# A change to a kernel

A Trainium2 kernel in raw Bass. Each change is traced through the code before it is run; then its result is given, and at the end why.

## The inputs

From the reference program:

~~~python
D_MODEL = 1024
BATCH = 1
SEQ = 512
DEPTH = 2
DEC_BATCH = 8
DEC_SEQ = 4
PAST_LEN = 2048
PAGE_SIZE = 128
N_MIXERS = 2
N_LRU_LAYERS = (DEPTH + 1) // 2
N_SWA_LAYERS = DEPTH // 2
D_RNN = D_MODEL
LRU_BLOCKS = 8
LRU_BLOCK = D_RNN // LRU_BLOCKS
CONV_W = 4
LRU_C = 8.0
N_HEADS = 16
HEAD_DIM = 64
N_KV_HEADS = 2
GROUP = N_HEADS // N_KV_HEADS
WINDOW = 128
BLK = WINDOW
QKV_DIM = (N_HEADS + 2 * N_KV_HEADS) * HEAD_DIM
D_FF = 4 * D_MODEL
ALPHA = (2.0 * DEPTH) ** 0.25
BETA = (8.0 * DEPTH) ** -0.25
LN_EPS = 1e-5
kernel_name = 'hybrid_rglru_swa_sink_decoder_step'
~~~

The reference program's inputs, by name, type and shape:

~~~text
x_prompt: float32 [1, 512, 1024]
x_sample: float32 [8, 4, 1024]
state_lru_h: float32 [1, 8, 1024]
state_lru_conv: float32 [1, 8, 3, 1024]
cache_swa_k: float32 [1, 8, 128, 2, 64]
cache_swa_v: float32 [1, 8, 128, 2, 64]
lru_w_x: float32 [1, 1024, 1024]
lru_b_x: float32 [1, 1024]
lru_w_y: float32 [1, 1024, 1024]
lru_b_y: float32 [1, 1024]
lru_conv_w: float32 [1, 4, 1024]
lru_conv_b: float32 [1, 1024]
lru_w_ga: float32 [1, 8, 128, 128]
lru_b_ga: float32 [1, 8, 128]
lru_w_gi: float32 [1, 8, 128, 128]
lru_b_gi: float32 [1, 8, 128]
lru_lam: float32 [1, 1024]
lru_w_out: float32 [1, 1024, 1024]
lru_b_out: float32 [1, 1024]
swa_w_qkv: float32 [1, 1024, 1280]
swa_b_qkv: float32 [1, 1280]
swa_sinks: float32 [1, 16]
swa_w_o: float32 [1, 1024, 1024]
swa_b_o: float32 [1, 1024]
mlp_w_up: float32 [2, 1024, 4096]
mlp_w_down: float32 [2, 4096, 1024]
ln1_g: float32 [2, 1024]
ln1_b: float32 [2, 1024]
ln2_g: float32 [2, 1024]
ln2_b: float32 [2, 1024]
~~~

## The kernel

This version passes the check below. Parts that the changes do not touch are left out, as marked.

~~~python
import numpy as np
import concourse.bass as bass
from concourse import mybir
from contextlib import ExitStack
F32 = mybir.dt.float32
F32R = mybir.dt.float32r
ALU = mybir.AluOpType
ACT = mybir.ActivationFunctionType
AX = mybir.AxisListType
D = 1024
SEQ, DEC_B, DEC_T = 512, 8, 4
NS = DEC_B * DEC_T
TOK = SEQ + NS
KT = D // 128
# ... lines 15 to 23 left out
HALF = [(0, 256), (256, TOK - 256)]
HW = TOK - 256
# ... lines 26 to 36 left out
def tile_pos(L, h, m):
    return 16 * L + 8 * h + m
TILES = (0, 1, 2, 4, 5, 6, 3, 7, 8, 12, 9, 16, 13, 10, 14, 11, 15)
DEC = TILES.index(16)
# ... lines 41 to 45 left out
BANKS = 8
def build(nc, xp_t, xs_t, vec, w_y, w_x, w_ga, w_gi, w_out, w_qkv, w_o, w_up, w_down,
          ck_t, cache_k, cache_v, y_t, small, k_p, v_p, k_s, v_s):
    ctx = ExitStack()
    with ctx:
        top = [nc.sbuf_base]
        def place(name, shape, dt, at=None):
            size = int(np.prod(shape[1:])) * 4
            if at is None:
                at = (top[0] + 31) // 32 * 32
                top[0] = at + size
            t = nc.alloc_sbuf_tensor_at(name, shape, dt, offset=at)
            t_at[name] = at
            return t
        t_at = {}
# ... lines 61 to 74 left out
        ones = place("ones", [128, 128], F32)
# ... lines 76 to 82 left out
        th_g = place("th_g", [128, 2, HW], F32)
        decay = place("decay", [128, 2, HW], F32)
        u = place("u", [128, 2, 3 + 256], F32)
        us = place("us", [128, 2, DEC_B, 3 + DEC_T], F32)
# ... lines 87 to 92 stand in the diff
        msq = place("msq", [128, HW], F32, t_at["decay"])
        relu = place("relu", [128, 2, HW], F32, t_at["xc_even"])
        h_sq = place("h_sq", [128, 2, HW], F32, t_at["th_g"])
# ... lines 96 to 98 left out
        h22 = place("h22", [128, 2, HW], F32, t_at["decay"])
# ... lines 100 to 132 left out
        bank = ctx.enter_context(nc.psum_tensor("bank", [128, BANKS, 512], F32))
        def sem(name):
            return ctx.enter_context(nc.semaphore(name))
        s_vec = sem("vec_loaded")
        s_xa = [sem(f"x_half_a_loaded_{k}") for k in range(4)]
        s_xb = sem("x_half_b_loaded")
        s_arrived = [sem(f"slab_arrived_{i}") for i in range(STAGES)]
        s_whi, s_wlo = sem("slab_hi_done"), sem("slab_lo_done")
        s_unit = sem("unit_done")
        s_evA, s_evV = sem("read_by_scalar"), sem("read_by_vector")
        s_xhi, s_xlo, s_res0 = sem("x_hi_done"), sem("x_lo_done"), sem("residual_ready")
        s_const = sem("constants_ready")
        s_sp, s_spe = sem("softplus_in"), sem("softplus_exp")
        s_dv = sem("derived_ready")
        s_halo, s_conv = sem("halo_ready"), sem("conv_done")
        s_xchi, s_xclo = sem("xc_hi_done"), sem("xc_lo_done")
        s_root, s_gated = sem("root_ready"), sem("gated_ready")
        s_scan, s_p = sem("scan_done"), sem("product_ready")
# ... lines 151 to 156 stand in the diff
        s_hhi, s_hsq, s_hlo = sem("hidden_hi"), sem("hidden_sq"), sem("hidden_lo")
        s_tsum = sem("weight_sum_ready")
        s_ssum = sem("token_sum_ready")
        s_scaled = sem("residual_scaled")
        s_shi, s_slo = sem("token_sum_hi_done"), sem("token_sum_lo_done")
        s_cache = sem("cache_loaded")
        s_tok = sem("token_major_transposed")
        s_tokc = sem("token_major_copied")
        s_sc, s_sm, s_max = sem("scores_done"), sem("scores_masked"), sem("max_ready")
        s_exp, s_den, s_nrm = sem("exp_done"), sem("denominators_ready"), sem("probs_normed")
        s_pt, s_pt_read = sem("probs_transposed"), sem("probs_t_copied")
        s_pv, s_ohi, s_olo = sem("values_done"), sem("mixed_hi"), sem("mixed_lo")
        s_rows, s_rowsc = sem("decode_rows_done"), sem("decode_rows_copied")
        s_fin, s_finsq, s_finvar = sem("final_sums_done"), sem("final_mean_squared"), sem("final_variance_ready")
        s_finstd, s_diag, s_finroot = sem("final_deviation_ready"), sem("diagonal_ready"), sem("final_root_spread")
        s_yfin = sem("y_out_vector")
        s_out, s_kept, s_kv_kept = sem("trunk_written"), sem("states_written"), sem("new_keys_values_written")
        s_seqA, s_seqV, s_seqP = sem("scalar_order"), sem("vector_order"), sem("pool_order")
        block = ctx.enter_context(nc.Block())
        def psum(l, c, p, t):
            n = chunk_unit(l, c, {P1: 6, P6: 6, P7: 6, P4: 6, P5: 4, P3: 4, P2: 2}[p])
            return bank[:, (n + t) % BANKS, :]
# ... lines 179 to 182 left out
        mark = {}
        special = {}
        def plan(name, who, banks=()):
            mark[name] = len(reader)
# ... lines 187 to 189 left out
        def bank_of(n):
            return special[n] if n in special else n % BANKS
# ... lines 192 to 201 left out
        def plan_tiles(name, L, banks=()):
            plan((name, L, 0), "V" * 8, banks)
            plan((name, L, 1, 0), "V" * ahead(L))
            plan(("ln", L, 0), "AV")
            plan((name, L, 1, 1), "V" * (8 - ahead(L)))
        def plan_mlp(l):
            plan(("ln", 2 * l, 1), "AV")
# ... lines 209 to 211 left out
            plan(("ln", 2 * l + 1, 0), "AV")
            plan(("last_rest", l), "A" * 3 + "V" * 8)
        def chunk_unit(l, c, at):
            if c == 0:
                return mark[("first", l)] + at
            if c < CHUNKS - 1:
                return mark[("loop", l)] + 32 * (c - 1) + at
            return mark[("last", l)] + at if at < 13 else mark[("last_rest", l)] + at - 13
# ... lines 220 to 228 left out
        def unit_of(name, L, h, m):
            if name == "down":
                return down_unit(L // 2, CHUNKS - 1, h, m)
            if h == 0:
                return mark[(name, L, 0)] + m
            return mark[(name, L, 1, 0)] + m if m < ahead(L) else mark[(name, L, 1, 1)] + m - ahead(L)
        plan_tiles("o", 0)
        plan_mlp(0)
        plan(("ln", 1, 1), "AV")
        plan(("qkv", 0, 0), "AAAA")
        plan(("qkv", 1, 0), "AAAA")
        ab = [(mark[("qkv", 0, 0)] + k) % BANKS for k in range(BANKS)]
# ... lines 241 to 245 left out
        plan(("qkv", 2, 1), "AA", FILL[0:2])
        def qkv_unit(g, h, t):
            return mark[("qkv", 1, 1, 2)] + t - 2 if (g, h) == (1, 1) and t >= 2 else mark[("qkv", g, h)] + t
# ... lines 249 to 254 stand in the diff
        uv = [w_up[l].rearrange("(k p) c -> p k c", p=128) for l in range(2)]
        dwv = [w_down[l].rearrange("(k p) c -> p k c", p=128) for l in range(2)]
        def quad(view, g, j):
# ... lines 258 to 284 left out
        def plan_mlp_jobs(l):
# ... lines 286 to 289 left out
            for c in range(1, CHUNKS - 1):
                ring[0] = w0 + 8 * c
                b = [arrive() for _ in range(4)]
                d = [arrive() for _ in range(4)]
# ... lines 294 to 324 left out
        for p in range(4):
            frees(("pair", p), mark[("y", 2 * p + 1)] + 2)
# ... lines 327 to 365 left out
        def _(sp):
# ... lines 367 to 372 left out
            def load(j, src):
                if emptied[j] is not None:
                    sp.wait_ge(s_wlo, emptied[j] + 1)
# ... lines 376 to 382 left out
            def load_down(l, c, i=0):
                for k, emptier in enumerate((T2, T3, T4, B22)):
                    sp.wait_ge(s_wlo, i * SPLITS + (split_no(l, c, emptier) + 1))
# ... lines 386 to 389 left out
            def load_blocks(l, c, i=0, freed=None):
                for b in range(4):
                    sp.wait_ge(s_wlo, i * SPLITS + freed[b])
# ... lines 393 to 423 left out
            for p in range(4):
# ... lines 425 to 432 left out
                sp.wait_ge(s_wlo, emptied[j] + 1)
# ... lines 434 to 478 left out
        def _(act):
# ... lines 480 to 485 left out
            def split(js):
                for j in js:
                    hi, _, raw = split_targets(j)
                    kind, w = jobs[j]
                    act.wait_ge(s_arrived[where[j][0]], where[j][1])
                    if kind == "w" and w >= SLOTS:
                        act.wait_ge(s_unit, free_at[w - SLOTS])
                    if kind == "g" and j >= 14:
                        act.wait_ge(s_unit, mark[("gate", 2 * ((j - 4) // 5) - 3)] + 4)
                    A(hi, raw, ACT.Copy).then_inc(s_whi, 1)
            def split_in(l, c, k, freed, i=0):
                j = split_no(l, c, k)
                hi, _, raw = split_targets(j)
                if k in SUMS:
                    act.wait_ge(s_tsum, i * 4 + (4 * ((CHUNKS - 2) * l + c - 1) + SUMS.index(k) + 1))
                else:
                    act.wait_ge(s_arrived[where[j][0]], i * 32 + where[j][1])
                act.wait_ge(s_unit, i * 32 + freed)
                A(hi, raw, ACT.Copy).then_inc(s_whi, 1)
            def unit(n):
                act.wait_ge(s_unit, n + 1)
# ... lines 507 to 550 left out
            def chain_root(s, last):
                _, n = HALF[s % 2]
                act.wait_ge(s_seqA, last)
                A(th_r[:, :, :n], th_r[:, :, :n], ACT.Sqrt).then_inc(s_root, 1)
            def chain_hi(s):
                p, (c0, n) = s // 2, HALF[s % 2]
                act.wait_ge(s_p, s + 1)
                A(m_hi[:, 2 * p:2 * p + 2, c0:c0 + n], z[:, s % 2, :, :n], ACT.Copy).then_inc(s_phi, 1)
# ... lines 559 to 566 left out
            def gelu(s, t):
                p, (_, n) = s // 2, HALF[s % 2]
                A(z[:, s % 2, t, :n], unit(mark[("y", s)] + t)[:, :n], ACT.Gelu_apprx_tanh,
                  bias=V("b_y", 2 * p + t)).then_inc(s_evA, 1)
            def gelu_in(t):
                A(z[:, 1, t, :], unit(mark[("y", 7)] + t)[:, :HW], ACT.Identity, bias=V("b_y", 6 + t))\
                    .then_inc(s_evA, 1)
            for s in range(8):
                h, (_, n) = s % 2, HALF[s % 2]
# ... lines 576 to 602 left out
                if s >= 1:
                    act.wait_ge(s_unit, mark[("gate", s - 1)] + 4)
                A(xc_hi[:, :, :n], xc[s % 2][:, :, :n], ACT.Copy).then_inc(s_xchi, 1)
# ... lines 606 to 621 left out
            def square(L, h, m):
                c0, n = HALF[h]
                pos = tile_pos(L, h, m)
                act.wait_ge(s_evV, read_by(unit_of("down" if L % 2 else "o", L, h, m) + 1, "V"))
                if pos >= 2:
                    act.wait_ge(s_s2, pos - 1)
# ... lines 628 to 631 left out
            act.wait_ge(s_evA, read_by(mark[("y", 7)] + 2, "A"))
# ... lines 633 to 636 left out
            def norm_stats(L, h):
                _, n = HALF[h]
                m0 = mark[("ln", L, h)]
                idx = 2 * L + h
                if idx:
                    act.wait_ge(s_xhat, 4 * idx)
# ... lines 643 to 648 stand in the diff
                for k in range(KT):
                    act.wait_ge(s_xhat, 4 * idx + k // 2 + 1)
                    g, b = V("ln_g", L * KT + k), V("ln_b", L * KT + k)
# ... lines 652 to 659 left out
            def tiles(L, early, late):
# ... lines 661 to 664 left out
                for m in range(4 if L == 0 else KT, KT):
                    split(early[m:m + 1])
# ... lines 667 to 676 left out
            def up(l, q, c=0, i=0):
# ... lines 678 to 680 left out
                act.wait_ge(s_unit, i * 24 + (n0 + 1))
                act.wait_ge(s_hsq, i * 8 + (t0 + 1))
                A(relu[:, q % 2, :n], bank[:, n0 % BANKS, :n], ACT.Relu).then_inc(s_evA, 1)
                act.wait_ge(s_evA, i * 8 + read_by(n0 + 1, "A"))
                A(m_hi[:, q % 4, c0:c0 + n], relu[:, q % 2, :n], ACT.Square).then_inc(s_hhi, 1)
            def token_sum(l, n, hi, raw):
                act.wait_ge(s_ssum, 4 * l + n)
                A(hi, raw, ACT.Copy).then_inc(s_shi, 1)
            def keep(l, c, i, p, t, dst):
                n0 = chunk_unit(l, c, p + t)
                act.wait_ge(s_unit, i * 32 + (n0 + 1))
                A(dst, psum(l, c, p, t)[:, 0:dst.shape[1]], ACT.Copy).then_inc(s_evA, 1)
            def hidden(l, c, i, n, t, h, ready):
                c0, w = HALF[h]
                act.wait_ge(*ready)
                A(m_hi[:, t:t + 2, c0:c0 + w], (h11, h12, h21, h22)[n][:, :, 0:w], ACT.Copy).then_inc(s_hhi, 2)
            def chunk(l, c, i=0):
# ... lines 698 to 723 left out
                act.wait_ge(s_unit, i * 32 + product_done(l, c, P4))
                b0 = chunk_unit(l, c, 6) % BANKS
# ... lines 726 to 733 left out
            def scale_residual(l, h):
                c0, n = HALF[h]
                if h == 0:
                    act.wait_ge(s_ylo, 8 * 4 * l + 8)
                else:
                    act.wait_ge(s_ssum, 4 * l + 3)
                for t in range(4):
                    a = acc[:, 2 * t:2 * t + 2, c0:c0 + n]
                    A(a, a, ACT.Copy, scale=ALPHA).then_inc(s_scaled, 1)
            def mlp(l):
# ... lines 744 to 770 left out
                split(range(j7, j7 + 4))
                for q in range(4):
                    for k in ((0, 1), (2,), (3,), ())[q]:
                        split([j7 + 4 + k])
# ... lines 775 to 780 stand in the diff
                up(l, 6, CHUNKS - 1)
                gj = job_at[("qkv", 0)][0]
                def beside(t):
                    if t == 1:
# ... lines 785 to 797 left out
            def qkv(g, h, ts=range(4)):
                c0, n = HALF[h]
                for t in ts:
# ... lines 801 to 805 left out
                    else:
                        bq = dv[:, 4, i - 2:i - 1]
                        if h == 1:
                            ordered(A(q_s[:, :, i - 2, :], src[:, 256:n].rearrange("p (b t) -> p b t", t=DEC_T),
                                      ACT.Identity, bias=bq, scale=HD ** -0.5))
# ... lines 811 to 817 stand in the diff
            norm_apply(1, 1, lambda t: qkv(1, 0, [t]))
            def exponentials(o):
                w = step_width(TILES[o])
                act.wait_ge(s_max, o + 1)
# ... lines 822 to 825 left out
            def take_transposes(o):
# ... lines 827 to 829 left out
                ins = A(probs_t[:, o % 2, 0, :], bank[:, TRANS[0], :], ACT.Copy)
                if step_width(TILES[o]) > WIN:
                    ordered(ins)
                    rows = NS if TILES[o] == 16 else 128
                    ins = A(probs_t[0:rows, o % 2, 1, :], bank[0:rows, TRANS[1], :], ACT.Copy)
                ins.then_inc(s_pt_read, 1)
            def take_mixed(o):
                act.wait_ge(s_pv, o + 1)
                dst, src = mixed(o, x_hi)
                A(dst, src, ACT.Copy).then_inc(s_ohi, 1)
# ... lines 840 to 854 left out
            A(v_tok[:, :, :], bank[:, FILL[0], :].rearrange("p (n d) -> p n d", n=NB), ACT.Copy).then_inc(s_tokc, 1)
            act.wait_ge(s_tok, 2)
            A(k_tok[:, :], bank[:, FILL[1], 0:128], ACT.Copy).then_inc(s_tokc, 1)
            A(kv_new[:, :, :], bank[0:NS, FILL[1], 128:384].rearrange("p (n d) -> p n d", n=2), ACT.Copy)\
# ... lines 859 to 862 left out
            for o in range(2, 17):
# ... lines 864 to 872 left out
                if o == DEC:
                    act.wait_ge(s_rows, 1)
                    A(rows16[:, :, :, :], bank[:, PV[o % 2], 0:256].rearrange("p (v b d) -> p v b d", v=2, b=2),
                      ACT.Copy).then_inc(s_rowsc, 1)
# ... lines 877 to 891 left out
        def _(dve):
# ... lines 893 to 898 left out
            def split(js):
                for j in js:
                    hi, lo, raw = split_targets(j)
                    dve.wait_ge(s_whi, j + 1)
                    vt.tensor_tensor(lo, raw, hi.bitcast(F32), ALU.subtract).then_inc(s_wlo, 1)
            def split_in(l, c, k, i=0):
# ... lines 905 to 907 left out
                vt.tensor_tensor(lo, raw, hi.bitcast(F32), ALU.subtract).then_inc(s_wlo, 1)
            def weight_sum(l, c, k, i=0):
# ... lines 910 to 917 left out
                if k != T1:
                    dve.wait_ge(s_tsum, i * 4 + (n + SUMS.index(k)))
                if k == T1 and c > 1:
                    dve.wait_ge(s_wlo, i * SPLITS + (split_no(l, c - 1, T1) + 1))
                if k in (T2, T4):
                    dve.wait_ge(s_wlo, i * SPLITS + (split_no(l, c, B11 if k == T2 else B21) + 1))
                vt.tensor_tensor(dst, a, b, ALU.subtract).then_inc(s_tsum, 1)
            def halves(k):
                return x_hi[:, k:k + 4, 0:256].bitcast(F32), x_lo[:, k:k + 4, 0:256].bitcast(F32)
            def token_sums_12(l):
# ... lines 928 to 934 left out
                vt.tensor_tensor(raw_b[:, :, 0:256], raw_b[:, :, 0:256], lo, ALU.subtract).then_inc(s_ssum, 1)
            def token_sum_3(l, part):
                hi, lo = halves(0)
                if part == 0:
# ... lines 939 to 941 left out
                    vt.tensor_tensor(raw_a[:, :, 0:256], acc[:, 0:4, 256:512], hi, ALU.subtract).then_inc(s_seqV, 1)
                else:
                    dve.wait_ge(s_seqV, seq[0])
                    vt.tensor_tensor(raw_a[:, :, 0:256], raw_a[:, :, 0:256], lo, ALU.subtract).then_inc(s_ssum, 1)
# ... lines 946 to 950 left out
            def token_lo(l, n, lo, hi, raw):
                dve.wait_ge(s_shi, 4 * l + n)
                vt.tensor_tensor(lo, raw, hi.bitcast(F32), ALU.subtract).then_inc(s_slo, 1)
            def unit(n):
                dve.wait_ge(s_unit, n + 1)
                return bank[:, bank_of(n), :]
            def x_split(h, ks=range(4)):
                c0, n = HALF[h]
                for k in ks:
                    dve.wait_ge(s_xhi, 4 * h + k + 1)
                    vt.tensor_tensor(x_lo[:, 2 * k:2 * k + 2, c0:c0 + n], acc[:, 2 * k:2 * k + 2, c0:c0 + n],
                                     x_hi[:, 2 * k:2 * k + 2, c0:c0 + n].bitcast(F32), ALU.subtract).then_inc(s_xlo, 1)
            vt.memset(ones[:, :], 1.0 / D).then_inc(s_const, 1)
# ... lines 964 to 1009 left out
            def gated(s):
                _, n = HALF[s % 2]
                dve.wait_ge(s_evA, read_by(mark[("gate", s)] + 4, "A"))
                vt.scalar_tensor_tensor(th_g[:, :, :n], th_g[:, :, :n], 1.0, xc[s % 2][:, :, :n], ALU.add, ALU.mult)\
                    .then_inc(s_gated, 1)
            def recur(s):
# ... lines 1016 to 1044 left out
                if s < 7:
                    dve.wait_ge(s_evA, read_by(mark[("y", s)] + 2, "A"))
# ... lines 1047 to 1049 left out
            def conv_lo(s):
                n = HALF[s % 2][1]
                dve.wait_ge(s_xchi, s + 1)
                if s:
                    dve.wait_ge(s_unit, mark[("gate", s - 1)] + 4)
                vt.tensor_tensor(xc_lo[:, :, :n], xc[s % 2][:, :, :n], xc_hi[:, :, :n].bitcast(F32), ALU.subtract)\
                    .then_inc(s_xclo, 1)
            def product_lo(s):
                p, (c0, n) = s // 2, HALF[s % 2]
                dve.wait_ge(s_phi, s + 1)
                vt.tensor_tensor(m_lo[:, 2 * p:2 * p + 2, c0:c0 + n], z[:, s % 2, :, :n],
                                 m_hi[:, 2 * p:2 * p + 2, c0:c0 + n].bitcast(F32), ALU.subtract).then_inc(s_plo, 1)
# ... lines 1062 to 1065 left out
            for s in range(8):
# ... lines 1067 to 1073 left out
                dve.wait_ge(s_evA, read_by(mark[("x", s)] + 2, "A"))
# ... lines 1075 to 1126 left out
            def tile_done(L, h, m, src, n_read):
# ... lines 1128 to 1132 left out
                pos = tile_pos(L, h, m)
# ... lines 1134 to 1136 left out
                if pos:
                    dve.wait_ge(s_s1, pos)
                s1 = sums[h][0]
                if m == 0:
                    vt.tensor_copy(s1[:, :n], acc[:, m, c0:c0 + n]).then_inc(s_s1, 1)
                else:
                    vt.tensor_tensor(s1[:, :n], acc[:, m, c0:c0 + n], s1[:, :n], ALU.add).then_inc(s_s1, 1)
            def norm_stats(L, h):
                _, n = HALF[h]
                m0 = mark[("ln", L, h)]
                idx = 2 * L + h
                dve.wait_ge(s_evA, read_by(m0 + 1, "A"))
                ordered(vt.tensor_tensor(msq[:, :n], mean[:, :n], mean[:, :n], ALU.mult))
# ... lines 1150 to 1155 stand in the diff
                idx = 2 * L + h
                def pair(a, t):
                    return a[:, 2 * t:2 * t + 2, c0:c0 + n]
                def wide(a):
                    return a[:, 0:n].rearrange("p (o n) -> p o n", o=1).broadcast_to([128, 2, n])
                def low(t):
# ... lines 1162 to 1164 left out
                    vt.tensor_tensor(pair(x_lo, t), pair(acc, t), pair(x_hi, t).bitcast(F32), ALU.subtract)\
                        .then_inc(s_ylo, 2)
                for t in range(4):
                    seq[0] += 1
                    vt.tensor_tensor(pair(acc, t), pair(acc, t), wide(mean), ALU.subtract).then_inc(s_seqV, 1)
# ... lines 1170 to 1182 left out
            def tiles(name, L, early, late):
# ... lines 1184 to 1187 left out
                for m in range(4 if L == 0 else KT, KT):
                    add_tile(name, L, 0, m)
                    if m % 2:
                        split(early[m // 2:m // 2 + 1])
# ... lines 1192 to 1198 left out
            def up(l, q, c=0, i=0):
# ... lines 1200 to 1208 left out
                vt.tensor_tensor(m_lo[:, q % 4, c0:c0 + n], h_sq[:, q % 2, :n],
                                 m_hi[:, q % 4, c0:c0 + n].bitcast(F32), ALU.subtract).then_inc(s_hlo, 1)
            def accumulate(l, c, h, m, i=0):
# ... lines 1212 to 1214 left out
                dve.wait_ge(s_unit, i * 32 + (n0 + 1))
# ... lines 1216 to 1218 left out
                vt.tensor_tensor(a, bank[:, n0 % BANKS, :n], a, ALU.add).then_inc(s_evV, 1)
            def accumulate_pair(l, h, m):
                c0, n = HALF[h]
                n0 = down_unit(l, 0, h, m)
                b0 = n0 % BANKS
                a = acc[:, m:m + 2, c0:c0 + n]
                dve.wait_ge(s_unit, n0 + 2)
                dve.wait_ge(s_scaled, 8 * l + 4 * h + m // 2 + 1)
                vt.tensor_tensor(a, bank[:, b0:b0 + 2, :n], a, ALU.add).then_inc(s_evV, 2)
            def combine(l, c, i, at, p, kept, kept_at):
                n0 = chunk_unit(l, c, at)
                dve.wait_ge(s_unit, i * 32 + (n0 + 1))
# ... lines 1231 to 1239 left out
            def hidden_lo(l, c, i, n, t, h):
                c0, w = HALF[h]
                dve.wait_ge(s_hhi, i * 8 + ((CHUNKS * l + c) * 8 + 2 * n + 2))
                vt.tensor_tensor(m_lo[:, t:t + 2, c0:c0 + w], (h11, h12, h21, h22)[n][:, :, 0:w],
                                 m_hi[:, t:t + 2, c0:c0 + w].bitcast(F32), ALU.subtract).then_inc(s_hlo, 2)
# ... lines 1245 to 1295 left out
            def mlp(l):
# ... lines 1297 to 1307 left out
                def sums(t):
                    if t < 3:
                        accumulate_pair(l, 0, 2 * t + 2)
                norm_apply(2 * l, 1, sums, first_sums,
# ... lines 1312 to 1347 left out
                    accumulate(l, CHUNKS - 2, 1, m)
                for q in range(4):
                    for k in ((0, 1), (2,), (3,), ())[q]:
                        split([j7 + 4 + k])
# ... lines 1352 to 1357 stand in the diff
                def ups(t):
                    if t == 0:
                        up(l, 6, CHUNKS - 1)
                def tail(t):
# ... lines 1362 to 1366 left out
                        add_tile("down", L, 1, 2 * t - 2)
                        add_tile("down", L, 1, 2 * t - 1)
                norm_apply(L, 0, tail, ups,
# ... lines 1370 to 1375 stand in the diff
            split([o1])
            dve.wait_ge(s_res0, 2 * KT)
            add_tile("o", 0, 0, 0)
# ... lines 1379 to 1381 left out
            add_tile("o", 0, 0, 3)
            gated(7)
            recur(7)
# ... lines 1385 to 1390 stand in the diff
            def mask_max(o):
                T = TILES[o]
                w = step_width(T)
# ... lines 1394 to 1422 left out
            def mixed_lo(o):
                dve.wait_ge(s_ohi, o + 1)
                dst, src = mixed(o, x_lo)
                hi, _ = mixed(o, x_hi)
                vt.tensor_tensor(dst, src, hi.bitcast(F32), ALU.subtract).then_inc(s_olo, 1)
# ... lines 1428 to 1448 left out
            dve.wait_ge(s_wlo, job_at[("o", 1, 0)][0] + 8)
# ... lines 1450 to 1455 left out
            def centre(t):
                dve.wait_ge(s_sqt, tile_pos(3, 1, 2 * t + 1) + 1)
                seq[0] += 1
                vt.tensor_tensor(columns(t), columns(t), spread(mean_bank), ALU.subtract).then_inc(s_seqV, 1)
# ... lines 1460 to 1485 left out
        def _(pool):
# ... lines 1487 to 1496 left out
            def low_product(s):
                p, (c0, n) = s // 2, HALF[s % 2]
                pool.wait_ge(s_phi, s + 1)
                pt.tensor_tensor(m_lo[:, 2 * p:2 * p + 2, c0:c0 + n], z[:, s % 2, :, :n],
                                 m_hi[:, 2 * p:2 * p + 2, c0:c0 + n].bitcast(F32), ALU.subtract).then_inc(s_plo, 1)
# ... lines 1502 to 1506 left out
            def add_square(L, h, m):
                _, n = HALF[h]
# ... lines 1509 to 1512 left out
                if pos:
                    pool.wait_ge(s_s2, pos)
                if m == 0:
                    pt.tensor_copy(s2[:, :n], squares[:, pos % 2, :n]).then_inc(s_s2, 1)
                else:
                    pt.tensor_tensor(s2[:, :n], squares[:, pos % 2, :n], s2[:, :n], ALU.add).then_inc(s_s2, 1)
            def residual(L, h):
                c0, n = HALF[h]
                idx = 2 * L + h
                for k in range(KT):
                    a = acc[:, k, c0:c0 + n]
                    if L == 1:
                        pool.wait_ge(s_ylo, 8 * 3 + (k + 1 if h else 2))
# ... lines 1526 to 1553 left out
            pool.wait_ge(s_unit, down_unit(0, CHUNKS - 2, 0, 7) + 1)
# ... lines 1555 to 1566 left out
            def slab_lo(j):
                hi, lo, raw = split_targets(j)
                pool.wait_ge(s_whi, j + 1)
                pool.wait_ge(s_wlo, j)
                pt.tensor_tensor(lo, raw, hi.bitcast(F32), ALU.subtract).then_inc(s_wlo, 1)
# ... lines 1572 to 1589 left out
        def _(pe):
            mm = nc.tensor.matmul
            def free_bank(n):
                if n >= BANKS:
                    prev = used_before(n)
                    who = reader[prev]
                    pe.wait_ge(s_evA if who == "A" else s_evV, read_by(prev + 1, who))
            def product(n, width, pieces, gate={}):
                out = bank[:, bank_of(n), :width]
                last = len(pieces) - 1
                for k, (wh, wl, xh, xl) in enumerate(pieces):
                    if k in gate:
                        pe.wait_ge(*gate[k])
                    mm(out, wh, xh, start=(k == 0), stop=False)
                    mm(out, wh, xl, start=False, stop=False)
                    ins = mm(out, wl, xh, start=False, stop=(k == last))
                ins.then_inc(s_unit, 1)
# ... lines 1607 to 1612 left out
            def pair_unit(n, w0, t, h):
                free_bank(n)
# ... lines 1615 to 1620 left out
            def gates(s):
                p, h = s // 2, s % 2
                n = HALF[h][1]
                pe.wait_ge(s_wlo, job_at[("gates", p)][0] + 1)
                pe.wait_ge(s_xclo, s + 1)
                for t in range(2):
                    for g in range(2):
                        n0 = mark[("gate", s)] + 2 * t + g
                        free_bank(n0)
                        off = 256 * t + 128 * g
                        product(n0, n, [(gate_hi[:, p % 2, off:off + 128], gate_lo[:, p % 2, off:off + 128],
                                         xc_hi[:, t, :n], xc_lo[:, t, :n])])
# ... lines 1633 to 1638 stand in the diff
                pe.wait_ge(s_s2, tile_pos(L, h, 7) + 1)
                free_bank(n0 + 1)
                mm(bank[:, (n0 + 1) % BANKS, :n], ones[:, :], sums[h][1][:, :n], start=True, stop=True)\
                    .then_inc(s_unit, 1)
            def group_by_k(ns, h, pieces_of, ready, middle=None):
                width = HALF[h][1]
                for n in ns:
                    free_bank(n)
                for k in range(KT):
                    for on in ready(k):
                        pe.wait_ge(*on)
                    for t, n in enumerate(ns):
                        wh, wl, xh, xl = pieces_of(t)[k]
                        out = bank[:, n % BANKS, :width]
                        mm(out, wh, xh, start=(k == 0), stop=False)
                        mm(out, wh, xl, start=False, stop=False)
                        ins = mm(out, wl, xh, start=False, stop=(k == KT - 1))
                        if k == KT - 1:
                            ins.then_inc(s_unit, 1)
                    if k == 2 and middle:
                        middle()
            def group_by_half(n0, h, pieces_of, ready, middle=None, early=3):
                width = HALF[h][1]
                for t in range(4):
                    free_bank(n0 + t)
                def step(t, k):
                    wh, wl, xh, xl = pieces_of(t)[k]
                    out = bank[:, bank_of(n0 + t), :width]
                    mm(out, wh, xh, start=(k == 0), stop=False)
                    mm(out, wh, xl, start=False, stop=False)
                    ins = mm(out, wl, xh, start=False, stop=(k == KT - 1))
                    if k == KT - 1:
                        ins.then_inc(s_unit, 1)
                for k in range(4):
# ... lines 1673 to 1676 left out
                    if middle and k == early:
                        middle()
                for t in range(4):
                    for k in range(4, KT):
                        if t == 0:
# ... lines 1682 to 1687 stand in the diff
            for s in range(8):
                p, h = s // 2, s % 2
                j, w0 = job_at[("pair", p)]
                if s == 0:
# ... lines 1692 to 1694 left out
                    group_by_k(range(2), 0, pieces0,
                               lambda k: ((s_xlo, k // 2 + 1), (s_wlo, k // 4 + 1)))
                else:
                    if s == 1:
                        pe.wait_ge(s_xlo, 8)
                    pe.wait_ge(s_wlo, j + 2)
                    for t in range(2):
                        pair_unit(mark[("x", s)] + t, w0, t, h)
                if s:
                    gates(s - 1)
                pe.wait_ge(s_wlo, j + 4)
                for t in range(2):
                    pair_unit(mark[("y", s)] + t, w0 + 2, t, h)
            def one_step(n0, t, k, h, pieces_of):
                wh, wl, xh, xl = pieces_of(t)[k]
                out = bank[:, (n0 + t) % BANKS, :HALF[h][1]]
                mm(out, wh, xh, start=(k == 0), stop=False)
                mm(out, wh, xl, start=False, stop=False)
                ins = mm(out, wl, xh, start=False, stop=(k == KT - 1))
                if k == KT - 1:
                    ins.then_inc(s_unit, 1)
            def two_tiles(n0, pieces_of):
                for t in range(2):
                    free_bank(n0 + t)
# ... lines 1719 to 1724 left out
            def first_tiles(n0, j, pieces_of):
                def step(t, k):
                    one_step(n0, t, k, 0, pieces_of)
                for pair in ((0, 1), (2, 3)):
                    for t in pair:
                        free_bank(n0 + t)
                    for k in range(KT - 2):
                        pe.wait_ge(s_wlo, j + 1 + k // 2)
# ... lines 1733 to 1736 left out
                pe.wait_ge(s_wlo, j + 4)
# ... lines 1738 to 1741 left out
            def late_tile(m):
                j, w0 = job_at[("o", 1, m // 4)]
                n0 = unit_of("o", 2, 0, m)
                pe.wait_ge(s_wlo, j + 4)
                pe.wait_ge(s_olo, 8)
                free_bank(n0)
                product(n0, HALF[0][1], quad_pieces(w0, m % 4, 0))
            def project(l):
                L = 2 * l
                src = (m_hi, m_lo) if l == 0 else (x_hi, x_lo)
                for h in range(l, 2):
                    for m in range(KT):
                        j, w0 = job_at[("o", l, m // 4)]
                        if l == 0 and h == 0:
# ... lines 1756 to 1758 left out
                            if m == 4:
                                group_by_half(n0, 0, lambda t: quad_pieces(w0, t, 0, *src),
                                              lambda k: ((s_wlo, j + 1 + k // 2),))
# ... lines 1762 to 1776 left out
            def down(l, c, h, w0, i=0):
# ... lines 1778 to 1781 left out
                for k in range(4):
                    pe.wait_ge(s_hlo, i * 8 + (t0 + k + 1))
                    if h == 0 and 0 < c < CHUNKS - 1:
                        pe.wait_ge(s_wlo, i * SPLITS + (split_no(l, c, DOWN[k]) + 1))
                    elif h == 0:
                        pe.wait_ge(s_wlo, slabs_of(l, c) + 5 + k)
                    for m in range(4):
# ... lines 1789 to 1793 left out
                        if k == 3:
                            ins.then_inc(s_unit, 1)
# ... lines 1796 to 1798 left out
            def up(l, c, h, w0, ts=range(4)):
                if h == 0:
                    pe.wait_ge(s_wlo, slabs_of(l, c) + 4)
# ... lines 1802 to 1805 left out
            def winograd(l, c, p, t, w0, i, k_w, width, xs, fresh, free):
# ... lines 1807 to 1816 left out
                ins.then_inc(s_unit, 3 if (p, t) == (P4, 1) else 1)
            def chunk_up(l, c, w0, i=0):
# ... lines 1819 to 1829 left out
                def weights(k_w):
                    pe.wait_ge(s_wlo, i * SPLITS + (split_no(l, c, k_w) + 1))
# ... lines 1832 to 1897 left out
            def scores(o):
# ... lines 1899 to 1904 left out
                if T < 16:
# ... lines 1906 to 1908 left out
                    for v in range(2):
                        for e in range(2):
                            ins = mm(bank[:, b0 + v, 256 * e:256 * e + w],
                                     q_tile(2 * (T % 4) + e)[HD * v:HD * v + HD, WIN * n:WIN * n + WIN],
                                     k_t[HD * v:HD * v + HD, lo:lo + w], start=True, stop=True)
                else:
                    pe.wait_ge(s_cache, 32)
                    for v in range(2):
                        for bq in range(2):
                            for j in range(4):
# ... lines 1919 to 1921 left out
                                mm(out[:, 0:WIN], qs, kc_t[HD * v:HD * v + HD, b, :], start=True, stop=True)
                                ins = mm(out[:, WIN:WIN + NS], qs, k_t[HD * v:HD * v + HD, SEQ:TOK],
# ... lines 1924 to 1936 left out
            def values(o):
# ... lines 1938 to 1945 left out
                for v in range(2):
# ... lines 1947 to 1949 left out
                    for kb, blk in enumerate(blocks):
                        ins = mm(out, v_tok[:, blk, HD * v:HD * v + HD],
# ... lines 1952 to 1954 left out
            def decode_rows():
# ... lines 1956 to 1958 left out
                for v in range(2):
                    for bq in range(2):
                        at = 256 * v + 128 * bq
                        out = bank[:, PV[o % 2], 64 * (2 * v + bq):64 * (2 * v + bq) + HD]
                        mm(out, probs_t[0:NS, o % 2, 1, at:at + 128], kv_new[:, 1, HD * v:HD * v + HD],
                           start=True, stop=False)
                        for j in range(4):
                            ins = mm(out[32 * j:32 * j + 32, :], probs_t[:, o % 2, 0, at + 32 * j:at + 32 * j + 32],
                                     vc[:, 4 * bq + j, HD * v:HD * v + HD], start=False, stop=True)
                ins.then_inc(s_rows, 1)
            def decode_columns():
                pe.wait_ge(s_rowsc, 1)
                for v in range(2):
                    for bq in range(2):
                        ins = mm(bank[HD * v:HD * v + HD, PV[DEC % 2], 128 * bq:128 * bq + 128],
                                 rows16[:, v, bq, :], ident, start=True, stop=True)
# ... lines 1975 to 1984 stand in the diff
                if g == 2:
                    pe.wait_ge(s_wlo, j + 2)
                    pair_unit(n0, w0, t, h)
                    return
# ... lines 1989 to 1995 stand in the diff
            qkv(1, 1, 0)
            scores(2)
            qkv(1, 1, 1)
# ... lines 1999 to 2033 left out
            mean_of, squares_of = sums[1]
            pe.wait_ge(s_s1, tile_pos(3, 1, 6) + 1)
            mm(bank[:, mean_bank, 0:HW], ones[:, :], mean_of[:, :], start=True, stop=False)
            pe.wait_ge(s_evV, read_by(unit_of("down", 3, 1, 7) + 1, "V"))
            mm(bank[:, mean_bank, 0:HW], ones[:, :], acc[:, KT - 1, 256:TOK], start=False, stop=True).then_inc(s_fin, 1)
            for b in range(3):
                out = bank[0:96, column_bank, b:b + 1]
                mm(out, mean_of[:, 96 * b:96 * b + 96], ones[:, 0:1], start=True, stop=False)
                ins = mm(out, acc[:, KT - 1, 256 + 96 * b:352 + 96 * b], ones[:, 0:1], start=False, stop=True)
            ins.then_inc(s_fin, 1)
            last = tile_pos(3, 1, 7)
            pe.wait_ge(s_s2, last)
            pe.wait_ge(s_sqt, last + 1)
            for b in range(3):
                out = bank[0:96, square_bank, b:b + 1]
                mm(out, squares_of[:, 96 * b:96 * b + 96], ones[:, 0:1], start=True, stop=False)
                ins = mm(out, sqt[:, last % 2, 96 * b:96 * b + 96], ones[:, 0:1], start=False, stop=True)
            ins.then_inc(s_fin, 1)
            pe.wait_ge(s_diag, 1)
            for b in range(3):
                ins = mm(bank[:, root_bank, 96 * b:96 * b + 96], ones[0:96, :], diag[:, b, :], start=True, stop=True)
# ... lines 2055 to 2125 left out
~~~

## The check

Each version is built for the chip and then run in the instruction-level simulator with its race detector on. The run must end, and the outputs must be finite and agree with the reference within bounds. A version can fail by a data race, a semaphore race, a deadlock, NaN or inf, wrong values, a read of memory that it has not written, or a refusal by the build. The simulator fills memory that was never written with NaN and refuses most reads of bytes that still belong to an earlier tile.

## Change 1, to the kernel above

~~~diff
--- before.py
+++ after.py
@@ -87,6 +87,9 @@
         sums = [[place("sum_a", [128, HW], F32, t_at["z"]), place("sumsq_a", [128, HW], F32, t_at["z"] + 4 * HW)],
                 [place("sum_b", [128, HW], F32), place("sumsq_b", [128, HW], F32)]]
         sqt = place("sqt", [128, 2, HW], F32, t_at["sq"])
+        red_lo = place("red_lo", [128, 2, HW], F32R)
+        red_hi = place("red_hi", [128, 2, HW], F32R, t_at["u"])
+        ones_r = place("ones_r", [128, 128], F32R, t_at["decay"] + 4 * HW)
         xc = [xc_at, place("xc_odd", [128, 2, HW], F32, t_at["sum_b"])]
         mean = place("mean", [128, HW], F32, t_at["th_r"])
         rstd = place("rstd", [128, HW], F32, t_at["th_r"] + 4 * HW)
@@ -151,6 +154,7 @@
         s_phi, s_plo = sem("product_hi_done"), sem("product_lo_done")
         s_gelu = sem("last_gelu_done")
         s_sqt, s_s1, s_s2 = sem("square_ready"), sem("sum_added"), sem("square_added")
+        s_redhi, s_redlo, s_ones = sem("sum_hi_done"), sem("sum_lo_done"), sem("ones_rounded")
         s_var, s_std = sem("variance_ready"), sem("deviation_ready")
         s_xhat, s_y, s_ylo, s_res = sem("normed"), sem("y_ready"), sem("y_lo_done"), sem("residual_done")
         s_yout = [sem("y_out_even"), sem("y_out_odd")]
@@ -249,6 +253,9 @@
         plan_tiles("o", 2, [FILL[m % 2] for m in range(KT)])
         plan_mlp(1)
         mean_bank, column_bank, square_bank, root_bank = (bank_of(unit_of("down", 3, 1, m)) for m in range(4))
+        SPLIT_SUMS = ((1, 0), (1, 1), (3, 0))
+        def sum_no(L, h, part):
+            return 2 * SPLIT_SUMS.index((L, h)) + part
         def read_by(n, who):
             return sum(1 for r in reader[:n] if r == who)
         yv, xv, ov, qv, pv = (w.rearrange("(k p) c -> p k c", p=128) for w in (w_y, w_x, w_out, w_qkv, w_o))
@@ -643,6 +650,14 @@
                 A(mean[:, :n], unit(m0)[:, :n], ACT.Copy).then_inc(s_evA, 1)
                 act.wait_ge(s_var, idx + 1)
                 A(rstd[:, :n], msq[:, :n], ACT.Sqrt).then_inc(s_std, 1)
+            def sum_hi(L, h, part):
+                _, n = HALF[h]
+                no = sum_no(L, h, part)
+                act.wait_ge((s_s1, s_s2)[part], tile_pos(L, h, 7) + 1)
+                if no >= 2:
+                    act.wait_ge(s_unit, mark[("ln", *SPLIT_SUMS[no // 2 - 1])] + part + 1)
+                    act.wait_ge(s_redlo, no - 1)
+                A(red_hi[:, part, :n], sums[h][part][:, :n], ACT.Copy).then_inc(s_redhi, 1)
             def norm_apply(L, h, beside=lambda t: None):
                 c0, n = HALF[h]
                 idx = 2 * L + h
@@ -775,6 +790,8 @@
                     up(l, q, CHUNKS - 1)
                 for m in range(KT):
                     square(L, 0, m)
+                sum_hi(L, 0, 0)
+                sum_hi(L, 0, 1)
                 up(l, 4, CHUNKS - 1)
                 norm_stats(L, 0)
                 up(l, 5, CHUNKS - 1)
@@ -811,7 +828,9 @@
                         A(q_tile(i - 2)[:, c0:c0 + 256], src[:, 0:256], ACT.Identity, bias=bq, scale=HD ** -0.5)\
                             .then_inc(s_evA, 1)
             qj = [job_at[("qkv", g)][0] for g in range(3)]
+            sum_hi(1, 1, 0)
             split([qj[1]])
+            sum_hi(1, 1, 1)
             norm_stats(1, 1)
             split(range(qj[1] + 1, qj[1] + 4))
             qkv(0, 0)
@@ -1150,6 +1169,14 @@
                 vt.tensor_tensor(msq[:, :n], unit(m0 + 1)[:, :n], msq[:, :n], ALU.subtract).then_inc(s_evV, 1)
                 dve.wait_ge(s_evV, read_by(m0 + 2, "V"))
                 vt.tensor_scalar(msq[:, :n], msq[:, :n], 0.0, EPS, ALU.max, ALU.add).then_inc(s_var, 1)
+            def sum_lo(L, h, part):
+                _, n = HALF[h]
+                no = sum_no(L, h, part)
+                dve.wait_ge(s_redhi, no + 1)
+                if no >= 2:
+                    dve.wait_ge(s_unit, mark[("ln", *SPLIT_SUMS[no // 2 - 1])] + part + 1)
+                vt.tensor_tensor(red_lo[:, part, :n], sums[h][part][:, :n], red_hi[:, part, :n].bitcast(F32),
+                                 ALU.subtract).then_inc(s_redlo, 1)
             def norm_apply(L, h, after_low=lambda t: None, after_mult=lambda t: None, after_centre=lambda: None,
                            after_root=lambda: None):
                 c0, n = HALF[h]
@@ -1352,6 +1379,9 @@
                     up(l, q, CHUNKS - 1)
                 for m in range(KT):
                     add_tile("down", L, 0, m)
+                vt.tensor_copy(ones_r[:, :], ones[:, :]).then_inc(s_ones, 1)
+                sum_lo(L, 0, 0)
+                sum_lo(L, 0, 1)
                 up(l, 4, CHUNKS - 1)
                 norm_stats(L, 0)
                 gj = job_at[("qkv", 0)][0]
@@ -1370,6 +1400,8 @@
                            after_centre=lambda: up(l, 5, CHUNKS - 1))
                 for m in range(4, KT):
                     add_tile("down", L, 1, m)
+                    if l == 0 and m == KT - 1:
+                        sum_lo(L, 1, 0)
                     if l == 0 and m > 4:
                         split([gj + m - 4])
             o1 = job_at[("o", 0, 1)][0]
@@ -1385,6 +1417,7 @@
             tiles("o", 0, (), next_slabs(("mlp", 0)))
             mlp(0)
             qj = job_at[("qkv", 1)][0]
+            sum_lo(1, 1, 1)
             split([qj])
             norm_stats(1, 1)
             norm_apply(1, 1, after_centre=lambda: split([qj + 1, qj + 2]), after_root=lambda: split([qj + 3]))
@@ -1633,6 +1666,15 @@
             def norm_sums(L, h):
                 _, n = HALF[h]
                 n0 = mark[("ln", L, h)]
+                if (L, h) in SPLIT_SUMS:
+                    pe.wait_ge(s_ones, 1 + L // 2)
+                    for part in range(2):
+                        pe.wait_ge(s_redlo, sum_no(L, h, part) + 1)
+                        free_bank(n0 + part)
+                        out = bank[:, (n0 + part) % BANKS, :n]
+                        mm(out, ones_r[:, :], red_hi[:, part, :n], start=True, stop=False)
+                        mm(out, ones_r[:, :], red_lo[:, part, :n], start=False, stop=True).then_inc(s_unit, 1)
+                    return
                 pe.wait_ge(s_s1, tile_pos(L, h, 7) + 1)
                 free_bank(n0)
                 mm(bank[:, n0 % BANKS, :n], ones[:, :], sums[h][0][:, :n], start=True, stop=True).then_inc(s_unit, 1)
@@ -1682,6 +1724,8 @@
                             for on in ready(k):
                                 pe.wait_ge(*on)
                         step(t, k)
+                    if middle and early == KT + t:
+                        middle()
             pe.wait_ge(s_const, 1)
             for _ in range(WARM):
                 mm(bank[:, BANKS - 1, 0:128], ones[:, :], ones[:, :], start=True, stop=True)
@@ -1975,10 +2019,10 @@
                 ins.then_inc(s_pv, 1)
             project(0)
             mlp(0)
-            def qkv_group(g, h, middle=None):
+            def qkv_group(g, h, middle=None, early=3):
                 j, w0 = job_at[("qkv", g)]
                 group_by_half(qkv_unit(g, h, 0), h, lambda t: quad_pieces(w0, t, h),
-                              lambda k: ((s_wlo, j + k // 2 + 1), (s_ylo, 8 * (2 + h) + k + 1)), middle)
+                              lambda k: ((s_wlo, j + k // 2 + 1), (s_ylo, 8 * (2 + h) + k + 1)), middle, early)
             def qkv(g, h, t):
                 j, w0 = job_at[("qkv", g)]
                 n0 = qkv_unit(g, h, t)
@@ -1989,7 +2033,7 @@
                 free_bank(n0)
                 product(n0, HALF[h][1], quad_pieces(w0, t, h))
             ident = V("ident", 0, 128)
-            qkv_group(0, 0, lambda: norm_sums(1, 1))
+            qkv_group(0, 0, lambda: norm_sums(1, 1), KT)
             qkv_group(1, 0)
             qkv_group(0, 1, lambda: scores(0))
             scores(1)
~~~

### Trace

1. The hunks, in order:
   - SBUF: `red_lo` is new space of 2*288*4 = 2304 B. `red_hi` lies over `u`. `ones_r` lies over `decay` at +1152 B.
   - Semaphores `s_redhi`, `s_redlo`, `s_ones` are added.
   - `SPLIT_SUMS` and `sum_no` number the split sums 0 to 5.
   - ACT gets `sum_hi`, called twice in `mlp` for (L,0) and twice before and after `split([qj[1]])` for (1,1).
   - DVE gets `sum_lo` and the `ones_r` copy. The calls sit in `mlp`, after `add_tile("down", 1, 1, 7)`, and before `split([qj])`.
   - PE `norm_sums` gets a two-matmul branch on F32R operands for the three listed sums.
   - `group_by_half` gets a second place for `middle`, and `qkv_group(0, 0, ..., KT)` passes early=8.

2. Space and aliases. HW = 544-256 = 288. `u` takes 2*259*4 = 2072 B, and `us` starts at the next multiple of 32, at +2080. `red_hi` takes 2304 B, so it covers `u` and the first 224 B of `us`. Are the conv states still wanted at that time? Recurrence step 7 ends before `tiles("o", 0, ...)` on DVE, but the store of states and its wait are in left-out lines, so that point stays undecided. `ones_r` covers bytes 1152 to 1663 of `decay`, past `msq` (bytes 0 to 1151). It shares them with `h22`, whose DVE reader `hidden_lo` belongs to middle chunks and waits for the ACT copy through `s_hhi`. DVE issues the `ones_r` copy in the last chunk, after that reader. The space total cannot be formed from the printed lines.

3. Operand legality. PE reads `ones_r`, `red_hi` and `red_lo`, all F32R and all in SBUF, each written under its F32R name by ACT or DVE. Output width is 256 or 288 fp32, at most 1152 B, inside one 2 KiB bank. The first matmul has start=True and the second start=False on the same bytes, so the sum accumulates. 1/1024 is a power of two, so rounding it loses nothing.

4. Counts for the split. Numbers: (1,0) is 0,1; (1,1) is 2,3; (3,0) is 4,5. ACT issues them in that order and so does DVE. For no=2, `sum_hi` waits `s_redlo` >= 1, which is the low part of no=0, the earlier user of `red_hi[:, 0]`. It also waits on `s_unit` for ln(1,0) part 0, the PE reader. For no=5 it waits `s_redlo` >= 4, the low part of no=3, which is right. `s_ones` is 1 after mlp(0) and 2 after mlp(1). The waits are 1+1//2 = 1 and 1+3//2 = 2.

5. Can `sum_lo(1, 1, 0)` lock DVE? It waits `s_redhi` >= 3, from ACT's `sum_hi(1, 1, 0)` right after mlp(0). That waits `s_s1` >= 16+8+7+1 = 32, given by the `add_tile` just before on DVE. The only DVE work withheld meanwhile is `split([gj + 3])`. PE needs this for k=6,7 of qkv(0,0), while the ACT copy needs only older units, the sum and the low part of no=0. No cycle appears in the printed lines.

6. Now `group_by_half` with early=8. The first loop runs k=0..3, and `k == early` never holds. In the second loop, t=0 runs k=4..7, and at k=7 `step` does `ins.then_inc(s_unit, 1)`. Only then does `early == KT + t` hold with t=0, so `norm_sums(1, 1)` runs. Is this the order in which units are numbered?

7. The plan is `plan(("ln", 1, 1), "AV")`, then `plan(("qkv", 0, 0), "AAAA")`. Let m = mark[("ln",1,1)], so the sums are units m and m+1, and qkv(0,0) takes m+2 to m+5. No hunk alters the plan. Before the change, `middle` ran after k=3, ahead of any stop, so `s_unit` went m+1 (mean), m+2 (squares), m+3 (qkv t=0). After it, `s_unit` goes:
   - to m+1 by qkv t=0, which is in bank (m+2)%8;
   - to m+2 by the mean product in bank m%8;
   - to m+3 by the squares product in bank (m+1)%8.

8. Who reads by these numbers? ACT `norm_stats(1, 1)` does `A(mean[:, :n], unit(m0)[:, :n], ACT.Copy)` with a wait of `s_unit` >= m+1. That is met by qkv t=0. The mean matmuls into bank m%8 are issued after that increment. Does another wait hold ACT? Before `norm_stats`, ACT waits for `s_s2` in `sum_hi(1, 1, 1)`, `s_redlo` >= 2 and `s_unit` of ln(1,0). `s_xhat` >= 4*3 comes from the apply of (1,0). None comes from PE's ln(1,1) work. PE waits for `s_redlo` >= 3 and `free_bank(m)`, an older reader. Hence the ACT read of bank m%8 and the PE write of it have no edge between them.

9. The second reader: DVE `unit(m0 + 1)` waits `s_unit` >= m+2, now met by the mean's second matmul. The squares matmuls into bank (m+1)%8 come after it. DVE also waits for ACT's read of unit m, which gives nothing about part 1. PE part 1 waits `s_redlo` >= 4, produced by DVE before its `norm_stats`, so DVE may read the bank while PE writes it. The Trainium skill's PSUM page says a TensorE write and a VectorE or ScalarE access to one bank and quadrant at once raise a collision and are not arbitrated.

10. Could this be a semaphore race instead? All `s_unit` increments come from PE matmuls. The skill's TensorE page has matmuls complete in program order, so each wait has one determinate increment, merely the wrong one. For later qkv(0,0) readers, t=0 is waited at m+3, after all three, and t=1 at m+4, which is right. The displacement is confined to the two sums.

11. Other places. `norm_sums(1, 0)` and (3,0) keep their call order, each part giving one increment as before. Other `group_by_half` calls use early=3 or early=1, and `early == KT + t` is never true for them. The sum buffers lose their direct PE reader in the split cases. PE now follows `s_redlo`, so the sums' readers are finished by then.

12. Weighing: the state-buffer alias of `red_hi` is unseen and only possible. The missing order of the (1,1) sums follows from printed lines on every schedule, since ACT's and DVE's waits point one unit too early. The run should be stopped by the race detector on a PSUM bank of ln(1,1), before any wrong mean could reach the outputs. The forecast is a data race.

Verdict before the run: it fails with a data race (chance of passing: 4 in 100).

### Result

The version failed with a data race.

~~~text
PsumBankConflict: PSUM bank conflict (core 0): Activation READ(bank) and the earlier PE WRITE(bank) both use PSUM bank 6, partitions 0-31, and nothing orders them: the earlier instruction is PE instruction #4259 and engine Activation is only synchronized with PE instructions through #4257.
Prior Instruction I-9065 :  PE Matmult out=[dt.float32@bank_set+3072:[[4096, 128], [1, 288]]] in=[dt.float32r@red_lo_79_set:[[576, 128], [1, 288]], dt.float32r@ones_r_81_set:[[128, 128], [1, 128]]] start_tensor_calc=False stop_tensor_calc=True tile_size=(128, 128) tile_position=(0, 0)  update:S[unit_done]++1
Current Instruction I-1520 : ACT Activation wait:S[unit_done]>=327 out=[dt.float32@mean_83_set:[[288, 128], [1, 288]]] in=[dt.float32@bank_set+3072:[[4096, 128], [1, 288]], 0, 1, 0] func=ActivationFunctionType.Copy  update:S[read_by_scalar]++1
~~~

## Trying a fix

Steps 7 and 8 found it: m is 326, so Activation's `S[unit_done]>=327` is met by qkv tile 0, while PE #4259, the `red_lo` matmul, still writes bank 326 % 8 = 6. The sums must be issued before tile 0's closing k = 7 step.

~~~diff
--- before.py
+++ after.py
@@ -1725,6 +1725,6 @@
                                 pe.wait_ge(*on)
                         step(t, k)
-                    if middle and early == KT + t:
-                        middle()
+                        if middle and t == 0 and k == early:
+                            middle()
             pe.wait_ge(s_const, 1)
             for _ in range(WARM):
@@ -2034,5 +2034,5 @@
                 product(n0, HALF[h][1], quad_pieces(w0, t, h))
             ident = V("ident", 0, 128)
-            qkv_group(0, 0, lambda: norm_sums(1, 1), KT)
+            qkv_group(0, 0, lambda: norm_sums(1, 1), KT - 2)
             qkv_group(1, 0)
             qkv_group(0, 1, lambda: scores(0))
~~~

With `early` = 6 the sums run after tile 0's k = 6 step, so `s_unit` counts mean, squares, then tile 0, as planned. Both readers then wait for their own bank. The sums use banks apart from the four open groups. PE now waits for `s_redlo` >= 4 before any qkv(0, 0) unit ends; a slab wait in ACT's `split([qj[1]])` on such a unit would deadlock, which is unlikely. The `red_hi` alias and the pass for (3, 0) remain lesser risks. Chance of passing: 85 in 100.

The patched version passed the check.

The run confirms that issuing the sums before tile 0's closing step removes the race, and that the forecast's slab-wait deadlock, a guess about left-out lines, does not occur in the simulator; the patched version was not run on a chip. The patch cures the fault by restoring the order of units. It gives up one step of the delay: the sums now precede `step(0, 7)` instead of following it.

## Why change 1 failed

`s_unit` is one counter, and each reader waits for its unit's number plus one, so PE must finish units in the planned order, sums before qkv(0, 0). This rule comes from the code. Before the change, `middle` after k=3 ran ahead of every closing increment. A chip could go wrong too: ACT could read the bank before the mean is complete, and by the PSUM page, a PE write and an ACT read of one bank and quadrant at once raise an error and can return wrong data.

The trace in hindsight. Steps 6 to 8 decided it, and they hold. Recounted: `tile_pos(1, 1, 7) + 1` = 32, the `s_redlo` waits of 3 and 4 on PE, 224 B of `us` covered, and `s_xhat` 12 all hold. Step 9's DVE pair follows from the code, but no run showed it; the patch removes it too. Step 5's word "only" is too narrow: the DVE calls after `split([gj + 3])` are held back as well, `sum_lo(1, 1, 1)` among them, but the printed waits of `sum_hi(1, 1, 0)` need none of them. Step 2's doubt about `red_hi` over `u` and `us` rested on left-out lines. The patched version keeps that alias, and the simulator accepted it.

To carry over. When work that increments a shared counter is moved within one engine's stream, list the increments in their new order against the planned unit numbers, and check that the count each reader waits for is still reached only after that reader's own unit is done.
